# A change to a kernel

A Trainium2 kernel in Tile. Each change is traced through the code before it is run; then its result is given, and at the end why.

## The inputs

From the reference program:

~~~python
D_MODEL = 1024
BATCH = 1
SEQ = 256
DEPTH = 1
DEC_BATCH = 1
DEC_SEQ = 1024
PAST_LEN = 128
N_GROUPS = 4
D_POOL = D_MODEL
D_CONV = D_MODEL
D_FNET = D_MODEL
G_POOL = D_POOL // N_GROUPS
G_FNET = D_FNET // N_GROUPS
POOL_WINDOWS = (2, 4, 8, 16)
CONV_WIDTH = 31
CONV_PAD = CONV_WIDTH // 2
D_FF = 4 * D_MODEL
D_PLE = 256
N_BRANCH = 3
D_IN = D_POOL + 2 * D_CONV + D_FNET + N_BRANCH * D_MODEL
SPLITS = (D_POOL, D_POOL + 2 * D_CONV, D_POOL + 2 * D_CONV + D_FNET)
EPS = 1e-6
kernel_name = "hybrid_pool_conv_fourier_encoder"
_first_inputs = setup_inputs
_narrow_inputs = setup_inputs
~~~

The reference program's inputs, by name, type and shape:

~~~text
x_prompt: float32 [1, 256, 1024]
x_sample: float32 [1, 1024, 1024]
p_prompt: float32 [1, 1, 256, 256]
p_sample: float32 [1, 1, 1024, 256]
norm_mix_g: float32 [1, 1024]
w_in: float32 [1, 1024, 7168]
b_gate: float32 [1, 3072]
pool_w: float32 [1, 4, 256, 256]
pool_scale: float32 [1, 1024]
conv_w: float32 [1, 31, 1024]
conv_b: float32 [1, 1024]
conv_ln_g: float32 [1, 1024]
conv_ln_b: float32 [1, 1024]
conv_out_w: float32 [1, 1024, 1024]
fnet_w: float32 [1, 4, 256, 256]
w_o: float32 [1, 1024, 1024]
norm_ff_g: float32 [1, 1024]
w_ff1: float32 [1, 1024, 4096]
w_ff2: float32 [1, 4096, 1024]
norm_ple_g: float32 [1, 1024]
w_ple_gate: float32 [1, 1024, 1024]
w_ple_proj: float32 [1, 256, 1024]
final_norm_g: float32 [1024]
~~~

## The kernel

This version passes the check below. Parts that the changes do not touch are left out, as marked.

~~~python
from collections import deque
import numpy as np
import concourse.bass as bass
import concourse.tile as tile
from concourse import mybir
F32 = mybir.dt.float32
F32R = mybir.dt.float32r
AF = mybir.ActivationFunctionType
ALU = mybir.AluOpType
P = 128
KT = 8
S = 1024
R = 256
T = S + R
SLOT = 1288
WIDE = 1328
GAP = 15
TAPS = 31
CW = S + GAP + R
NB = ((0, 512), (512, 512), (1024, 256))
EW, OW = 642, 638
EPS = 1e-6
V_GMIX, V_GFF, V_GPLE, V_GFIN, V_BG, V_PS, V_CB, V_LG, V_LB, V_CWT = 0, 8, 16, 24, 32, 56, 64, 72, 80, 88
NV = V_CWT + KT * TAPS
NEDGE = 4 * 40
NCONST = NV + P + 10 + 1 + 4 + NEDGE
class Weights:
    def __init__(self, nc, pool, units):
        self.nc, self.pool, self.units = nc, pool, units
        self.raw, self.split = {}, {}
        self.loaded = self.prepared = self.at = 0
    def load(self, upto, parts=1):
        todo = []
        while self.loaded < min(upto, len(self.units)):
            i = self.loaded
            if self.units[i][1] is not None:
                self.raw[i] = self.pool.tile([P, 1024], F32, tag="wr", bufs=2, name=f"wr{i}")
                for c in range(0, 1024, 1024 // parts):
                    cols = slice(c, c + 1024 // parts)
                    todo.append(lambda t=self.raw[i][:, cols], src=self.units[i][1][:, cols]:
                                self.nc.sync.dma_start(out=t, in_=src))
            self.loaded += 1
        if parts > 1:
            return todo
        for f in todo:
            f()
    def load_into(self, tiles):
        for t in tiles:
            self.nc.sync.dma_start(out=t[:, :1024], in_=self.units[self.loaded][1])
            self.raw[self.loaded] = t[:, :1024]
            self.loaded += 1
    def prepare_parts(self, parts):
        raw = self.raw.pop(self.prepared)
        hi, lo = self.operands()
        for c in range(0, 1024, 1024 // parts):
            cols = slice(c, c + 1024 // parts)
            self.nc.vector.tensor_copy(out=hi[:, cols], in_=raw[:, cols])
            self.nc.vector.tensor_tensor(out=lo[:, cols], in0=raw[:, cols], in1=hi[:, cols].bitcast(F32),
                                         op=ALU.subtract)
            yield
    def operands(self):
        i = self.prepared
        self.prepared += 1
        self.split[i] = tuple(self.pool.tile([P, 1024], F32R, tag=t, bufs=3, name=f"{t}{i}") for t in ("wh", "wl"))
        return self.split[i]
    def prepare(self, upto):
        nc = self.nc
        while self.prepared < min(upto, len(self.units)):
            i = self.prepared
            self.load(i + 1)
            raw = self.raw.pop(i)
            eng = self.units[i][0]
            hi, lo = self.operands()
            if eng in "dq":
# ... lines 75 to 77 left out
            (nc.gpsimd if eng in "pq" else nc.vector).tensor_tensor(
                out=lo, in0=raw, in1=hi[:, :].bitcast(F32), op=ALU.subtract)
    def next(self, ahead=2, loads=3):
        i = self.at
        self.at += 1
        self.prepare(i + 1 + ahead)
        self.load(i + loads + ahead)
        return self.split.pop(i)
def trunk_tile(tc, nc, a):
    from contextlib import ExitStack
    with ExitStack() as ctx:
        _trunk(ctx, tc, nc, a)
def _trunk(ctx, tc, nc, a):
    cp = ctx.enter_context(tc.tile_pool(name="const", bufs=1))
    wp = ctx.enter_context(tc.tile_pool(name="wts", bufs=2))
    bp = ctx.enter_context(tc.tile_pool(name="big", bufs=1))
    dp = ctx.enter_context(tc.tile_pool(name="spill", bufs=1, space=bass.MemoryType.DRAM))
    pm = ctx.enter_context(tc.tile_pool(name="pm", bufs=2, space=bass.MemoryType.PSUM))
    pq = ctx.enter_context(tc.tile_pool(name="pq", bufs=2, space=bass.MemoryType.PSUM))
    ctx.enter_context(tc.manual_schedule(engines={mybir.EngineType.SP}))
    dve, act, pe, pool, sp = nc.vector, nc.scalar, nc.tensor, nc.gpsimd, nc.sync
    BUFS = dict(R=16, F=8, v=2, c=2, q=2, s=3)
    count = [0]
    def slot(tag, dt=F32, name="x"):
        count[0] += 1
        cols = WIDE if tag in "vc" else SLOT
        return bp.tile([P, cols], dt, tag=tag, bufs=BUFS[tag], name=f"{name}{count[0]}")
    def spill(cols, name):
        count[0] += 1
        return dp.tile([P, cols], F32, tag=f"{name}{count[0]}", name=f"d_{name}{count[0]}")
    def mm_psum():
        count[0] += 1
        return pm.tile([P, 1536], F32, tag="mm", name=f"mm{count[0]}")
    def sm_psum():
        count[0] += 1
        return pq.tile([P, 512], F32, tag="sm", name=f"sm{count[0]}")
    def f32(ap):
        return ap.bitcast(F32)
    cst = cp.tile([P, NCONST], F32, name="cst")
    o = NV
    ident = cst[:, o:o + P]
    o += P
    mhalf = cst[:, o:o + 10]
    o += 10
    ones_col = cst[:, o:o + 1]
    o += 1
    last_scale = cst[:, o:o + 4].rearrange("p (i s) -> p i s", i=2)
    o += 4
    edge = cst[:, o:o + NEDGE]
    mean_col = cp.tile([P, 1], F32, name="mean_col")
    dve.memset(mean_col, 1.0 / 1024.0)
    def vec(base, i):
        return cst[:, base + i:base + i + 1]
    bg = deque()
    def pump(budget):
        while bg and budget > 0:
            try:
                budget -= next(bg[0])
            except StopIteration:
                bg.popleft()
    def drain():
        pump(1e9)
    def passes(ps, w, x, wc, xo, blocks, first, last, between=None):
        (wh, wl), (xh, xl) = w, x
        for n, (ww, xx) in enumerate(((wh, xh), (wh, xl), (wl, xh))):
            for po, xb, size in blocks:
                ins = pe.matmul(ps[:, po:po + size], ww[:, wc:wc + P], xx[:, xo + xb:xo + xb + size],
                                start=first and n == 0, stop=last and n == 2)
                if between:
                    next(between, None)
        return ins
    TB = tuple((b, b, n) for b, n in NB)
    def mtile(ps, w, xs, wcs, blocks=TB, xo=0, first=True, last=True):
        for j, (x, wc) in enumerate(zip(xs, wcs)):
            passes(ps, w, x, wc, xo, blocks, first and j == 0, last and j == len(xs) - 1)
    def split(src, tag, name, cols=T, lo_tag=None, eng=dve):
        hi = slot(tag, dt=F32R, name=name + "h")
        lo = slot(lo_tag or tag, dt=F32R, name=name + "l")
        act.activation(out=hi[:, :cols], in_=src[:, :cols], func=AF.Copy)
        eng.tensor_tensor(out=lo[:, :cols], in0=src[:, :cols], in1=f32(hi[:, :cols]), op=ALU.subtract)
        return hi, lo
    def token_rsqrt(ss, lo=0, hi=T):
        n = (hi - lo) // P
        pc = sm_psum()
        for _ in token_sums(pc, ss, lo, hi):
            pass
        return rsqrt_of(pc, n)
    def token_sums(pc, ss, lo=0, hi=T):
        for j in range((hi - lo) // P):
            pe.matmul(pc[:, j:j + 1], ss[:, lo + j * P:lo + (j + 1) * P], ones_col, start=True, stop=True)
            yield
    def rsqrt_of(pc, n):
        count[0] += 1
        c = cp.tile([P, 10], F32, tag="cmp", bufs=2, name=f"cmp{count[0]}")
        r = cp.tile([P, 10], F32, tag="cmr", bufs=2, name=f"cmr{count[0]}")
        dve.tensor_scalar(out=c[:, :n], in0=pc[:, :n], scalar1=1.0 / 1024.0, scalar2=EPS,
                          op0=ALU.mult, op1=ALU.add)
        pool.tensor_tensor(out=r[:, :n], in0=c[:, :n], in1=mhalf[:, :n], op=ALU.pow)
        return r
    def token_rows(r, dst, lo=0, hi=T, by_dma=True):
        n = (hi - lo) // P
        if by_dma:
            ps = sm_psum()
            pe.matmul(ps[:n, :P], r[:, :n], ident, start=True, stop=True)
            count[0] += 1
            rt = cp.tile([10, P], F32, tag="cmt", bufs=1, name=f"cmt{count[0]}")
            act.activation(out=rt[:n, :], in_=ps[:n, :P], func=AF.Copy)
            d = dp.tile([1, T], F32, tag=f"rt{count[0]}", name=f"d_rt{count[0]}")
            sp.dma_start(out=d[:, lo:hi].rearrange("o (j p) -> (o j) p", p=P), in_=rt[:n, :])
            sp.dma_start(out=dst[:, lo:hi], in_=d[:, lo:hi].to_broadcast([P, hi - lo]))
            return
        for j0 in range(0, n, 4):
            ps = sm_psum()
            m = min(4, n - j0)
            for j in range(m):
                pe.matmul(ps[:, j * P:(j + 1) * P], r[:, j0 + j:j0 + j + 1].to_broadcast([P, P]), ident,
                          start=True, stop=True)
            act.activation(out=dst[:, lo + j0 * P:lo + (j0 + m) * P], in_=ps[:, :m * P], func=AF.Copy)
    def token_stat(ss, dst, by_dma=True):
        token_rows(token_rsqrt(ss), dst, by_dma=by_dma)
    def stat_steps(ss, dst, k0, k1):
        r = []
        return {k0: lambda: r.append(token_rsqrt(ss)), k1: lambda: token_rows(r[0], dst)}
    w_in = a["w_in"]
    folded = [spill(1024, "wf") for _ in range(8)]
    pool_in = [spill(2048, "wp") for _ in range(3)]
    w_fold = a["w_fold"]
    units = [("d", a["w_proj"][0]), ("d", a["w_proj"][1]), ("d", a["w_fnet"][0]), ("d", w_fold[0]), ("d", w_fold[1])]
    units += [("d", a["w_fnet"][1])] + [("p", w_fold[i]) for i in range(2, 6)] + [("q", w_fold[6]), ("q", w_fold[7])] + [(None, None)] * 2
    units += [("p", pool_in[g][:, n * 1024:(n + 1) * 1024]) for g in (2, 1, 0) for n in (1, 0)]
    units += [("a", w_in[24]), ("a", w_in[25])]
    units += [("a", folded[g]) for g in range(4)]
    units += [("a", a["w_sp"])]
    units += [("a", folded[4 + g]) for g in range(4)]
    for i in range(8):
        units += [("p", w_in[8 + i]), ("p", w_in[i])]
        if i < 7:
            units += [("p", w_in[26 + 2 * i]), ("p", w_in[27 + 2 * i])]
    units += [("p", w_in[40 + i]) for i in range(8)]
    units += [("d", a["w_conv"][i]) for i in range(8)]
    units += [("d", a["w_o"][i]) for i in range(8)]
    for j in range(8):
        units += [("d", a["w_ff1"][4 * j + i]) for i in range(4)]
        units += [("d", a["w_ff2"][4 * j + i]) for i in range(4)]
    units += [("q", a["w_gate"][i]) for i in range(8)] + [("p", a["w_gate"][i]) for i in range(5)]
    def row_tile(name):
        count[0] += 1
        return cp.tile([P, T], F32, tag="rb", bufs=1, name=f"{name}_{count[0]}")
    W = Weights(nc, wp, units)
    K8 = [k * P for k in range(KT)]
    def pool_raw(b, tag):
        t = slot(tag, name="wpr")
        sp.dma_start(out=t[:, :1024], in_=a["w_pool"][b])
        return t
    PARTS = (slice(0, 512), slice(512, T)), (slice(0, T),)
    pt = []
    halves = W.load(1, 2)
    halves[0]()
    for k in range(2):
        t = slot("q", name="pT")
        for cols in PARTS[k]:
            sp.dma_start(out=t[:, cols], in_=a["pT"][k][:, cols])
        pt.append(t)
        if k == 0:
            halves[1]()
    W.load(2)
    F = []
    for k in range(KT):
        t = slot("F", name="xT")
        sp.dma_start(out=t[:, :T], in_=a["xT"][k])
        F.append(t)
    sp.dma_start(out=cst, in_=a["cst"])
    wpr = pool_raw(0, "s")
    W.load(4)
    rb = row_tile("rb")
    proj_d = spill(8 * T, "proj")
    ph, mw_t, mw_d, X = [], [], [], []
    ss = slot("c", name="ss")
    def square(k):
        if k == 0:
            act.activation(out=ss[:, :T], in_=F[k][:, :T], func=AF.Square)
        else:
            sq = slot("v", name="sq")
            if k == 1:
                pool.tensor_tensor(out=sq[:, :T], in0=F[k][:, :T], in1=F[k][:, :T], op=ALU.mult)
            else:
                act.activation(out=sq[:, :T], in_=F[k][:, :T], func=AF.Square)
            dve.tensor_tensor(out=ss[:, :T], in0=ss[:, :T], in1=sq[:, :T], op=ALU.add)
    def proj(ps, w, i, k, between=None):
        passes(ps, w, ph[k], k * 512 + (i % 4) * P, 0, TB, k == 0, k == 1, between)
    prj = {}
    def proj_out(i, ps):
        st = slot("R" if i < 5 else "s", name="prj")
        act.activation(out=st[:, :T], in_=ps[:, :T], func=AF.Copy)
        prj[i] = st
    def proj_spill(i):
        sp.dma_start(out=proj_d[:, i * T:(i + 1) * T], in_=prj.pop(i)[:, :T])
# ... lines 275 to 287 left out
    def channel_map_out(g, pm_, ps_):
        t = slot("cv"[g % 2], dt=F32R, name="mw")
        for src, h, l, n in ((pm_[:, :512], t[:, :512], t[:, 512:1024], 512),
                             (ps_[:4], mid[0][:4, g * 256:(g + 1) * 256], mid[1][:4, g * 256:(g + 1) * 256], 256)):
            act.activation(out=h, in_=src, func=AF.Copy)
            dve.tensor_tensor(out=l, in0=src, in1=f32(h), op=ALU.subtract)
        mw_t.append(t)
    def xn_scale(k):
        dve.scalar_tensor_tensor(out=F[k][:, :T], in0=F[k][:, :T], scalar=vec(V_GMIX, k), in1=rb,
                                 op0=ALU.mult, op1=ALU.mult)
    def pool_slots():
        return slot("R", dt=F32R, name="wph"), slot("R", dt=F32R, name="wpl")
    def pool_split(raw, hi, lo):
        dve.tensor_copy(out=hi[:, :1024], in_=raw[:, :1024])
        dve.tensor_tensor(out=lo[:, :1024], in0=raw[:, :1024], in1=f32(hi[:, :1024]), op=ALU.subtract)
    first_u = []
    def fold_step(g, h, eng=act):
# ... lines 305 to 314 left out
        if g == 3:
# ... lines 316 to 321 left out
            for x, hi, lo in parts:
                dve.tensor_tensor(out=lo, in0=x, in1=f32(hi), op=ALU.subtract)
            return
        st = slot("s", name="wf")
        out = st[:, :1024].rearrange("p (n k j) -> p n k j", n=2, k=4)
        if eng is dve:
            dve.tensor_copy(out=out, in_=src)
        else:
# ... lines 330 to 332 left out
    def map_step(g, w):
        return g, *channel_map(g, w, sm_psum(), sm_psum()[:, :256])
    xnh = []
    def xn_hi(k):
        hi = slot("R", dt=F32R, name="xnh")
        xnh.append(hi)
        return act.activation(out=hi[:, :T], in_=F[k][:, :T], func=AF.Copy)
    def xn_lo(k, eng=dve):
        lo = slot("R", dt=F32R, name="xnl")
        ins = eng.tensor_tensor(out=lo[:, :T], in0=F[k][:, :T], in1=f32(xnh[k][:, :T]), op=ALU.subtract)
        X.append((xnh[k], lo))
        return ins
    E = mybir.EngineType
    with tc.manual_schedule(engines={E.PE, E.DVE, E.Activation, E.Pool}):
        steps = W.prepare_parts(2)
        for k in range(2):
            hi, lo = slot("R", dt=F32R, name="ph"), slot("R", dt=F32R, name="pl")
            next(steps)
            for cols in PARTS[k]:
                act.activation(out=hi[:, cols], in_=pt[k][:, cols], func=AF.Copy)
                dve.tensor_tensor(out=lo[:, cols], in0=pt[k][:, cols], in1=f32(hi[:, cols]), op=ALU.subtract)
            ph.append((hi, lo))
        for _ in steps:
            pass
        ct = slot("R", dt=F32R, name="ct")
        raws = [slot("R", name="wr") for _ in range(2)]
        wp = [pool_slots(), None]
        W.prepare(2)
        w = W.next(0, 1)
# ... lines 362 to 376 left out
        square(2)
        pool.dma_start(out=ct[:, :1156], in_=a["dft"][4][:, :1156])
        proj_out(1, pss[1])
        square(3)
        W.load_into(raws)
        def proj_tile(i):
            ps = mm_psum()
            proj(ps, w, i, 0)
            proj(ps, w, i, 1)
            return ps
# ... lines 387 to 465 left out
        xn_scale(6)
        xn_lo(5, pool)
        xn_hi(6)
        xn_lo(6)
# ... lines 470 to 477 left out
        for k in range(10):
            for n in range(2):
                j = k - 2 * n
                if 0 <= j < KT:
                    passes(pss_u[n], wu[n], X[j], K8[j], 0, TB, j == 0, j == KT - 1)
    msp_d = dp.tile([16, 1024], F32, tag="msp", name="d_msp")
    for n, t in enumerate((mid[0], mid[1], mid[0], mid[0])):
        act.dma_start(out=msp_d[4 * n:4 * n + 4, :], in_=f32(t[:4, :1024]))
    def fold(k):
# ... lines 487 to 490 left out
        yield .62
        dve.tensor_tensor(out=t[:, 513:1024], in0=x[:, 1:512], in1=x[:, 1023:512:-1], op=ALU.subtract)
        yield .62
        dve.tensor_tensor(out=x[:, 513:640], in0=x[:, 1025:1152], in1=x[:, 1279:1152:-1], op=ALU.add)
        dve.tensor_tensor(out=x[:, 642:769], in0=x[:, 1025:1152], in1=x[:, 1279:1152:-1], op=ALU.subtract)
        act.activation(out=x[:, 512:642:129], in_=x[:, 1024:1153:128], func=AF.Copy)
        act.activation(out=x[:, 640:641], in_=t[:, 256:257], func=AF.Copy)
        yield .4
        dve.tensor_tensor(out=x[:, 0:256], in0=t[:, 0:256], in1=t[:, 512:256:-1], op=ALU.add)
        dve.tensor_tensor(out=x[:, 256:512], in0=t[:, 0:256], in1=t[:, 512:256:-1], op=ALU.subtract)
        yield .67
        dve.tensor_tensor(out=x[:, 769:1024], in0=t[:, 513:768], in1=t[:, 1023:768:-1], op=ALU.subtract)
        dve.tensor_tensor(out=x[:, 1024:1280], in0=t[:, 513:769], in1=t[:, 1023:767:-1], op=ALU.add)
        yield .67
    pooled_d = [None] * 8
    def pooled(i, u):
        win = 1 + i // 2
# ... lines 508 to 510 left out
        for n in range(win):
# ... lines 512 to 520 left out
            yield 1.42
        for c0, c1, e0 in ((8, 16, 0), (1024, 1048, 8), (1288, 1296, 32)):
            dve.tensor_tensor(out=s[:, c0:c1], in0=s[:, c0:c1], in1=e[:, e0:e0 + c1 - c0], op=ALU.mult)
        r = bufs[win % 2]
        for c0, n, o0 in ((8, S, 0), (1040, R, S)):
            dve.scalar_tensor_tensor(out=r[:, o0:o0 + n], in0=s[:, c0:c0 + n], scalar=1.0 / (1 << win),
                                     in1=u[:, c0:c0 + n], op0=ALU.mult, op1=ALU.subtract)
        pooled_d[i] = spill(T, "pl")
        act.dma_start(out=pooled_d[i], in_=r[:, :T])
# ... lines 530 to 544 left out
    def single():
        w = W.next()
        ps = mm_psum()
        for j in range(KT):
            ins = passes(ps, w, X[j], K8[j], 0, TB, j == 0, j == KT - 1)
            if j in inside:
                with tc.issue_after(ins.ins):
                    inside.pop(j)()
        return ps
    def up_evac(i, ps):
        u = slot("v", name="up")
        for c0, c1 in ((0, 8), (1032, 1040), (1296, 1304)):
            pool.memset(u[:, c0:c1], 0.0)
        act.activation(out=u[:, 8:1032], in_=ps[:, :S], func=AF.Copy)
        act.activation(out=u[:, 1040:1296], in_=ps[:, S:T], func=AF.Copy)
        return u
    gate_d = []
    def gate(i):
        ps = single()
        st = slot("s", name="gt")
        act.activation(out=st[:, :T], in_=ps[:, :T], func=AF.Sigmoid, bias=vec(V_BG, i))
        d = spill(T, "gate")
        act.dma_start(out=d, in_=st[:, :T])
        gate_d.append(d)
    Z = []
    def zsplit(k):
        Z.append(split(F[k], "svcqFFFF"[k], "z", lo_tag="svcqFFFs"[k]))
        yield 1.4
    def fold_weights(g):
        p, m = slot("s", name="wf"), slot("s", name="wf")
        act.dma_start(out=p[:, :1024], in_=w_in[16 + 2 * g])
        act.dma_start(out=m[:, :1024], in_=w_in[17 + 2 * g])
        t = row_tile("wf")
        dve.tensor_tensor(out=t[:, :1024], in0=p[:, :1024], in1=m[:, :1024], op=ALU.add)
        yield 1.14
        dve.tensor_tensor(out=m[:, :1024], in0=p[:, :1024], in1=m[:, :1024], op=ALU.subtract)
        act.dma_start(out=folded[g], in_=t[:, :1024])
        act.dma_start(out=folded[4 + g], in_=m[:, :1024])
        yield 1.14
    fold_q = [fold(k) for k in range(KT)]
    for i, ps in enumerate(pss_u):
        bg.append(pooled(7 - i, up_evac(i, ps)))
        bg.append(fold_q.pop(0))
    with tc.issue_after(last[0].ins), tc.issue_after(last[1].ins):
        pump(12)
    for i in range(2, 8):
        ps = single()
# ... lines 592 to 596 left out
        with tc.issue_after(last[0].ins), tc.issue_after(last[1].ins):
            pump(13)
    bg.extend(zsplit(k) for k in range(KT - 1))
    for i in range(2):
        gate(i)
        pump(13)
    bg.append(zsplit(KT - 1))
    drain()
    EB = ((0, 0, 322), (512, 322, 320))
    OB = ((0, 0, 320), (512, 320, 318))
    u_d = {}
    def u_evac(key, ps, blocks, cols):
        st = slot("F", dt=F32R, name="u")
        for po, xo, n in blocks:
            act.activation(out=st[:, xo:xo + n], in_=ps[:, po:po + n], func=AF.Copy)
            dve.tensor_tensor(out=st[:, cols + xo:cols + xo + n], in0=ps[:, po:po + n],
                              in1=f32(st[:, xo:xo + n]), op=ALU.subtract)
        if key == ("e", "sp"):
            d = dp.tile([16, EW], F32, tag="usp", name="d_usp")
            for r, (r0, c0) in enumerate(((0, 0), (0, 0), (0, cols), (4, 0))):
                act.dma_start(out=d[4 * r:4 * r + 4, :], in_=f32(st[r0:r0 + 4, c0:c0 + cols]))
        else:
            d = spill(2 * cols, "u")
            act.dma_start(out=d, in_=f32(st[:, :2 * cols]))
        u_d[key] = d
    for g in range(4):
        w = W.next()
        ps = mm_psum()
        mtile(ps, w, Z, K8, EB)
        u_evac(("e", g), ps, EB, EW)
    wh, wl = W.next()
    dve.tensor_copy(out=wh.rearrange("p (k j) -> p k j", k=KT)[:, :, 4:8],
                    in_=f32(wl.rearrange("p (k j) -> p k j", k=KT)[:, :, 0:4]))
    ps = mm_psum()
    for k in range(KT):
        for n in range(2):
            for po, xb, size in EB:
                pe.matmul(ps[:, po:po + size], wh[:, K8[k]:K8[k] + P], Z[k][n][:, xb:xb + size],
                          start=k == 0 and n == 0, stop=k == KT - 1 and n == 1)
    u_evac(("e", "sp"), ps, EB, EW)
    for g in range(4):
        w = W.next()
        ps = mm_psum()
        mtile(ps, w, Z, K8, OB, xo=EW)
        u_evac(("o", g), ps, OB, OW)
    C = [None] * 8
    lsum = []
    def conv(i, v):
        acc = [slot("c", name="acc") for _ in range(2)]
        wt = lambda tap: vec(V_CWT, i * TAPS + tap)
        dve.tensor_scalar(out=acc[0][:, :CW], in0=v[:, 0:CW], scalar1=wt(0), scalar2=vec(V_CB, i),
                          op0=ALU.mult, op1=ALU.add)
        yield .9
        dve.tensor_scalar(out=acc[1][:, :CW], in0=v[:, 1:1 + CW], scalar1=wt(1), scalar2=None, op0=ALU.mult)
        yield .9
        for tap in range(2, TAPS):
            d = acc[tap % 2]
            dve.scalar_tensor_tensor(out=d[:, :CW], in0=v[:, tap:tap + CW], scalar=wt(tap), in1=d[:, :CW],
                                     op0=ALU.mult, op1=ALU.add)
            yield 1.48
        c = slot("F", name="vc")
        C[i] = c
        for o0, n, s0 in ((0, S, 0), (S, R, S + GAP)):
            dve.tensor_tensor(out=c[:, o0:o0 + n], in0=acc[0][:, s0:s0 + n], in1=acc[1][:, s0:s0 + n], op=ALU.add)
        yield 1.4
        if i == 0:
            t = slot("q", name="lsum")
            lsum.append(t)
            act.activation(out=t[:, :T], in_=c[:, :T], func=AF.Copy)
        else:
            t = lsum[0]
            dve.tensor_tensor(out=t[:, :T], in0=t[:, :T], in1=c[:, :T], op=ALU.add)
        yield 1.4
    SW, waiting, free = [], deque(), []
    def swish_splits():
        while free and waiting:
            SW.append(split(C[waiting.popleft()], "R", "sw"))
            yield 1.4
    def layernorm():
        t = lsum[0]
        mu = slot("v", name="mu")
        def mean():
            for b, n in NB:
                ps = sm_psum()
                pe.matmul(ps[:, :n], mean_col.to_broadcast([P, P]), t[:, b:b + n], start=True, stop=True)
                act.activation(out=mu[:, b:b + n], in_=ps[:, :n], func=AF.Copy)
        inside[6] = mean
        yield 1e9
        ss = slot("v", name="lss")
        for i in range(8):
            c = C[i]
            dve.tensor_tensor(out=c[:, :T], in0=c[:, :T], in1=mu[:, :T], op=ALU.subtract)
            yield 1.4
            if i == 0:
                act.activation(out=ss[:, :T], in_=c[:, :T], func=AF.Square)
            else:
                sq = slot("c", name="lsq")
                act.activation(out=sq[:, :T], in_=c[:, :T], func=AF.Square)
                dve.tensor_tensor(out=ss[:, :T], in0=ss[:, :T], in1=sq[:, :T], op=ALU.add)
                yield 1.4
        rb = row_tile("rb")
        inside.update(stat_steps(ss, rb, 2, 6))
        yield 1e9
        yield 1e9
        for i in range(8):
            c = C[i]
            dve.tensor_tensor(out=c[:, :T], in0=c[:, :T], in1=rb, op=ALU.mult)
            yield 1.4
            sg = slot("c", name="sw")
            act.activation(out=c[:, :T], in_=c[:, :T], func=AF.Identity, scale=vec(V_LG, i), bias=vec(V_LB, i))
            act.activation(out=sg[:, :T], in_=c[:, :T], func=AF.Sigmoid)
            dve.tensor_tensor(out=c[:, :T], in0=c[:, :T], in1=sg[:, :T], op=ALU.mult)
            yield 1.4
            waiting.append(i)
            yield from swish_splits()
    for i in range(8):
        pg = single()
        sg = slot("s", name="sg")
        act.activation(out=sg[:, :T], in_=pg[:, :T], func=AF.Sigmoid)
        pump(13.5)
        pa = single()
        v = slot("v", name="vp")
        for c0 in (0, GAP + S, GAP + S + GAP + R):
            pool.memset(v[:, c0:c0 + GAP], 0.0)
        dve.tensor_tensor(out=v[:, GAP:GAP + S], in0=pa[:, :S], in1=sg[:, :S], op=ALU.mult)
        dve.tensor_tensor(out=v[:, 2 * GAP + S:2 * GAP + T], in0=pa[:, S:T], in1=sg[:, S:T], op=ALU.mult)
        bg.append(conv(i, v))
        pump(12)
        for n in range(2 if i < 7 else 0):
            gate(2 + 2 * i + n)
            pump(13.5)
    bg.append(layernorm())
    for i in range(16, 24):
        gate(i)
        if i == 23:
            free.append(True)
            bg.appendleft(swish_splits())
        pump(13.5)
    drain()
    def reload(d, tag="s", name="rl", cols=T, dt=F32):
        t = slot(tag, dt=dt, name=name)
        (pool if dt == F32R else sp).dma_start(out=t[:, :cols], in_=d)
        return t
    X = SW
    M = [None] * 8
    D = [None] * 4
    def dft_load(i, tag):
        D[i] = slot(tag, dt=F32R, name="dft")
        pool.dma_start(out=D[i], in_=a["dft"][i])
    def contribute(m, gt, product):
        if M[m] is None:
            M[m] = slot("F", name="m")
            product(M[m])
        else:
            product(gt)
            dve.tensor_tensor(out=M[m][:, :T], in0=M[m][:, :T], in1=gt[:, :T], op=ALU.add)
    def conv_out(m, ps, gt):
        contribute(m, gt, lambda d: dve.tensor_tensor(
            out=d[:, :T], in0=ps[:, :T], in1=gt[:, :T], op=ALU.mult))
    def pool_out(m, r, gt):
        contribute(m, gt, lambda d: dve.scalar_tensor_tensor(
            out=d[:, :T], in0=r[:, :T], scalar=vec(V_PS, m), in1=gt[:, :T], op0=ALU.mult, op1=ALU.mult))
    MW, UP = {}, {}
    def m_load(g):
        t = MW[g] = slot("v", dt=F32R, name="mw")
        pool.dma_start(out=t[:, :1024], in_=mw_d[g])
        pool.dma_start(out=t[:16, 1024:1280], in_=msp_d[:, g * 256:(g + 1) * 256])
    def u_load(par, g):
        UP[(par, g)] = reload(u_d[(par, g)], "c", "u" + par, 2 * (EW if par == "e" else OW), F32R)
    def usp_load():
        nonlocal usp
        usp = slot("R", dt=F32R, name="usp")
        pool.dma_start(out=usp[:16, :EW], in_=u_d[("e", "sp")])
    usp = None
    PAIRS = ((("e", 0), ("e", 128)), (("e", 256), ("e", 384)), (("e", 512), ("o", 0)),
             (("o", 127), ("o", 254)), (("o", 382), ("o", 510)))
    def channel_dft(g, loc):
        ue, uo = UP[("e", g)], UP.pop(("o", g))
        mw = MW[g]
        for j, pair in enumerate(PAIRS):
            ps = sm_psum()
            t = slot("R", dt=F32R, name="pp")
            for q, (par, c0) in enumerate(pair):
                out = ps[:, q * 256:(q + 1) * 256]
                u, width, mo = (ue, EW, 0) if par == "e" else (uo, OW, 256)
                for z, (uu, mm) in enumerate(((0, mo), (0, 512 + mo), (width, mo))):
                    pe.matmul(out, u[:, uu + c0:uu + c0 + P], mw[:, mm:mm + 256],
                              start=z == 0, stop=par == "o" and z == 2)
                if par == "e":
                    pe.matmul(out, usp[:16, c0:c0 + P], mw[:16, 1024:1280], start=False, stop=True)
                loc[(par, c0)] = ((t, q * 256), (t, 512 + q * 256))
            act.activation(out=t[:, :512], in_=ps[:, :512], func=AF.Copy)
            dve.tensor_tensor(out=t[:, 512:1024], in0=ps[:, :512], in1=f32(t[:, :512]), op=ALU.subtract)
            if j == 2 and g == 0:
                last_tokens(g, loc, sm_psum()[:, :4])
# ... lines 792 to 794 left out
    def last_tokens(g, loc, ps):
# ... lines 796 to 806 left out
        last = loc["last"] = cp.tile([P, 8], F32, tag="last", bufs=2, name=f"last{count[0]}")
        if g == 0:
            last_evac(last, ps)
    def last_evac(last, ps):
        for ct in range(2):
            dve.tensor_tensor(
                out=last[:, 4 * ct:4 * ct + 4].rearrange("p (i s) -> p i s", i=2),
                in0=ps[:, 2 * ct:2 * ct + 2, None].to_broadcast([P, 2, 2]), in1=last_scale, op=ALU.mult)
    ungated, gated = deque(), deque()
    def gate_mult(eng):
        m, y, gt = ungated.popleft()
        eng.tensor_tensor(out=y[:, :T], in0=y[:, :T], in1=gt[:, :T], op=ALU.mult)
        gated.append((m, y))
    def gate_add():
        m, y = gated.popleft()
        dve.tensor_tensor(out=M[m][:, :T], in0=M[m][:, :T], in1=y[:, :T], op=ALU.add)
    def position_dft(m, loc):
        g, ct = divmod(m, 2)
        gt = reload(gate_d[16 + m])
        ps = mm_psum()
        def tab(i, o0, n):
            return D[i][:, o0:o0 + n], D[i + 1][:, o0:o0 + n]
        def terms(out, *ts):
            for j, (key, (hi, lo)) in enumerate(ts):
                (th, oh), (tl, ol) = loc[g][key]
                for n, (t, off, c) in enumerate(((th, oh, hi), (tl, ol, hi), (th, oh, lo))):
                    pe.matmul(out, t[:, off + ct * P:off + (ct + 1) * P], c,
                              start=j == 0 and n == 0, stop=j == len(ts) - 1 and n == 2)
# ... lines 835 to 852 left out
        add = [loc[g]["last"][:, 4 * ct + n:4 * ct + n + 1] for n in range(4)]
        for e in range(2):
            dve.scalar_tensor_tensor(out=y[:, 2 * e:512:4], in0=ps[:, e:256:2], scalar=add[e],
                                     in1=be[:, e::2], op0=ALU.add, op1=ALU.subtract)
            dve.scalar_tensor_tensor(out=y[:, 1020 + 2 * e:512:-4], in0=ps[:, 2 - e:256:2], scalar=add[e],
                                     in1=be[:, 2 - e::2], op0=ALU.add, op1=ALU.add)
        dve.tensor_tensor(out=y[:, 1:512:2], in0=ps[:, 1024:1280], in1=bo, op=ALU.subtract)
        dve.tensor_tensor(out=y[:, 1023:512:-2], in0=ps[:, 1024:1280], in1=bo, op=ALU.add)
        yield
# ... lines 862 to 865 left out
        yield
    steps = [("conv", 0), ("conv", 1)] + [("pool", 0), ("pool", 1)]
    steps += [s for m in range(2, 5) for s in (("conv", m), ("pool", 2 * m - 2), ("pool", 2 * m - 1))]
    steps += [("conv", m) for m in range(5, 8)]
    def step_load(kind, m):
        if kind == "conv":
            return reload(gate_d[8 + m], "s", "gt")
        return reload(pooled_d[m], "vc"[m % 2], "pl"), reload(gate_d[m], "q", "gt")
    loc = [{} for _ in range(4)]
    ahead = deque(step_load(*s) for s in steps[:2])
    for n, (kind, m) in enumerate(steps):
        if n + 2 < len(steps):
            ahead.append(step_load(*steps[n + 2]))
        now = ahead.popleft()
        if kind == "pool":
            pool_out(m, *now)
            continue
# ... lines 883 to 887 left out
        if m == 7:
            first = channel_dft(0, loc[0])
            inside.update({0: lambda: (usp_load(), dft_load(0, "R")),
                           1: lambda: dft_load(1, "R"),
                           2: lambda: (dft_load(2, "R"), dft_load(3, "R"))})
            inside.update({k: lambda: next(first) for k in range(4, KT)})
        if m == 0:
            pss = pair(X)
# ... lines 896 to 898 left out
    X = []
    bs = row_tile("bs")
    with tc.manual_schedule(engines={E.PE, E.DVE, E.Activation, E.Pool}):
        for _ in first:
            pass
        dve.tensor_tensor(out=now[:, :T], in0=ps[:, :T], in1=now[:, :T], op=ALU.mult)
        gated.append((7, now))
        for g in range(3):
# ... lines 907 to 910 left out
            for c in "0000C00C1C011C+1C111":
                if c == "+":
                    gate_mult(pool)
                    gate_add()
                else:
# ... lines 916 to 918 left out
            if g == 2:
                X += [split(M[k], "R", "mg", eng=(dve, pool)[k]) for k in range(2)]
            next(pos[1])
            gate_mult(pool)
            if g < 2:
                gate_add()
# ... lines 925 to 929 left out
        next(pos[0])
        gate_mult(pool)
        for _ in range(6):
            next(pos[1])
        X += [split(M[3], "R", "mg")]
        gate_add()
        next(pos[1])
        gate_mult(pool)
        for k in range(4, KT):
            if k > 5:
                gate_add()
            X.append(split(M[k], "R", "mg"))
    H = [None] * 8
    ss = None
    def square_sum(i, ss, h, lo=0, hi=T, tag="v", sq_tag="q"):
        if ss is None:
            ss = slot(tag, name="hss")
            act.activation(out=ss[:, lo:hi], in_=h[:, lo:hi], func=AF.Square)
        else:
            sq = slot(sq_tag, name="hsq")
            act.activation(out=sq[:, lo:hi], in_=h[:, lo:hi], func=AF.Square)
            dve.tensor_tensor(out=ss[:, lo:hi], in0=ss[:, lo:hi], in1=sq[:, lo:hi], op=ALU.add)
        return ss
    def scaled_split(h, g, name):
        hi = slot("R", dt=F32R, name=name + "h")
        lo = slot("R", dt=F32R, name=name + "l")
        act.activation(out=hi[:, :T], in_=h[:, :T], func=AF.Copy, scale=g)
        dve.scalar_tensor_tensor(out=lo[:, :T], in0=h[:, :T], scalar=g, in1=f32(hi[:, :T]),
                                 op0=ALU.mult, op1=ALU.subtract)
        return hi, lo
    def h_evac(i, ps):
        nonlocal ss
        x = reload(a["xT"][i])
        H[i] = slot("F", name="h")
        dve.tensor_tensor(out=H[i][:, :T], in0=ps[:, :T], in1=x[:, :T], op=ALU.add)
        ss = square_sum(i, ss, H[i])
# ... lines 966 to 969 left out
    X = [scaled_split(H[k], vec(V_GFF, k), "hn") for k in range(KT)]
    rb = row_tile("rb")
    stat = stat_steps(ss, rb, 2, 4)
    ss = None
    XP = []
    for j in range(8):
        hid = []
        pss = pair(X, between=stat) if j == 0 else []
        for i in range(4):
# ... lines 979 to 982 left out
            t = slot("s", name="ff")
            dve.scalar_tensor_tensor(out=t[:, :T], in0=ps[:, :T], scalar=0.0, in1=rb, op0=ALU.max, op1=ALU.mult)
            act.activation(out=t[:, :T], in_=t[:, :T], func=AF.Square)
            hi = slot(("v", "v", "c", "c")[i], dt=F32R, name="hh")
            lo = slot(("q", "q", "s", "s")[i], dt=F32R, name="hl")
            act.activation(out=hi[:, :T], in_=t[:, :T], func=AF.Copy)
            dve.tensor_tensor(out=lo[:, :T], in0=t[:, :T], in1=f32(hi[:, :T]), op=ALU.subtract)
            hid.append((hi, lo))
        for q in range(4):
# ... lines 992 to 997 left out
            for n in range(2):
                h = H[2 * q + n]
                dve.tensor_tensor(out=h[:, :T], in0=h[:, :T], in1=pss2[n][:, :T], op=ALU.add)
                if j == 7:
                    XP.append(scaled_split(h, vec(V_GPLE, 2 * q + n), "hp"))
                    ss = square_sum(2 * q + n, ss, h, tag="s", sq_tag="R" if q < 3 else "q")
    rb2 = slot("v", name="rb2")
    stat = stat_steps(ss, rb2, 2, 4)
    kept = {}
    fs = None
    def first_gate(i, ps, pj):
        nonlocal fs
        t = slot("s", name="pg")
        for po, xo, m in TB[:2]:
            dve.tensor_tensor(out=t[:, xo:xo + m], in0=ps[:, po:po + m], in1=rb2[:, xo:xo + m], op=ALU.mult)
        act.activation(out=t[:, :S], in_=t[:, :S], func=AF.Sigmoid)
        yield
        dve.tensor_tensor(out=t[:, :S], in0=t[:, :S], in1=pj[:, :S], op=ALU.mult)
        dve.tensor_tensor(out=H[i][:, :S], in0=H[i][:, :S], in1=t[:, :S], op=ALU.add)
        yield
        sq = slot("q", name="hsq")
        act.activation(out=sq[:, :S], in_=H[i][:, :S], func=AF.Square)
        yield
        if fs is None:
            fs = sq
        else:
# ... lines 1024 to 1045 left out
    with tc.manual_schedule(engines={E.PE, E.DVE, E.Activation, E.Pool}):
# ... lines 1047 to 1052 left out
        def quarter(t, n):
            return t[:, (n % 4) * R:(n % 4 + 1) * R]
        def gate_a(n):
            t = quarter(tk, n)
            dve.tensor_tensor(out=t, in0=pss[n][:, :R], in1=rb2[:, S:T], op=ALU.mult)
            act.activation(out=t, in_=t, func=AF.Sigmoid)
        def gate_b(n):
            i = order[n]
            t = quarter(tk, n)
            h = H[i][:, S:T]
            dve.tensor_tensor(out=t, in0=t, in1=quarter(pj2[i // 4], i), op=ALU.mult)
            dve.tensor_tensor(out=h, in0=h, in1=t, op=ALU.add)
        def gate_c(n, eng, between=lambda: None):
            i = order[n]
            h = H[i][:, S:T]
            sq = wk[:, (1 + n % 4) * R:(2 + n % 4) * R] if n else fs2
            act.activation(out=sq, in_=h, func=AF.Square)
            between()
            if n:
                eng.tensor_tensor(out=fs2, in0=fs2, in1=sq, op=ALU.add)
            act.activation(out=quarter(hy[i // 4], i), in_=h, func=AF.Copy, scale=vec(V_GFIN, i))
        def out_first(i, eng):
            y = H[i][:, :S]
            if eng is dve:
                dve.scalar_tensor_tensor(out=y, in0=y, scalar=vec(V_GFIN, i), in1=rb[:, :S],
                                         op0=ALU.mult, op1=ALU.mult)
            else:
                eng.tensor_tensor(out=y, in0=y, in1=rb[:, :S], op=ALU.mult)
            sp.dma_start(out=a["yT"][i][:, :S], in_=y)
        by_dve = {4: (0, 1), 5: (2,), 6: (3,)}
        by_pool = {4: (4,), 7: (5,)}
        base = W.at
        for n, i in enumerate(order):
# ... lines 1086 to 1096 left out
            for m in {4: (0, 1)}.get(n, (n - 3,) if n > 4 else ()):
                gate_c(m, pool)
            for k in by_dve.get(n, ()):
                out_first(k, dve)
# ... lines 1101 to 1108 left out
            if n == 1:
                next(steps, None)
            if n == 0:
                W.load_into([slot("s", name="wr") for _ in range(2)])
            for k in by_pool.get(n, ()):
                out_first(k, pool)
            if n != 2:
                W.prepare(base + n + 1)
            if 0 < n < 3:
                k = 3 + n
                act.activation(out=H[k][:, :S], in_=H[k][:, :S], func=AF.Copy, scale=vec(V_GFIN, k))
        gate_b(7)
        gate_c(7, dve)
# ... lines 1122 to 1124 left out
        token_rows(r, rb, S, T, by_dma=False)
        for q in (2, 3, 0, 1):
            y = hy[q // 2][:, (q % 2) * 2 * R:(q % 2 + 1) * 2 * R].rearrange("p (k t) -> p k t", t=R)
            dve.tensor_tensor(out=y, in0=y, in1=rb[:, None, S:T].to_broadcast([P, 2, R]), op=ALU.mult)
            (sp, act)[q % 2].dma_start(out=a["yT"][2 * q:2 * q + 2, :, S:T].rearrange("k p t -> p k t"), in_=y)
def _round12(x):
    m, e = np.frexp(x.astype(np.float32).astype(np.float64))
    return np.ldexp(np.round(m * 4096.0) / 4096.0, e).astype(np.float32)
def _dft_tables():
    t = np.zeros((5, P, SLOT), np.float64)
    s = np.arange(P)[:, None].astype(np.float64)
    pi = np.pi
    def put(i, o, v):
        t[i, :, o:o + v.shape[1]] = v
    e = np.arange(258)[None, :]
    d = np.arange(256)[None, :]
    odd = 2 * d + 1
    for h in range(2):
# ... lines 1143 to 1157 left out
    put(0, 1028, b)
    c = np.arange(P)[None, :]
    for k in range(2):
        put(4, k * P, np.cos(2 * pi * (((s + 128 * k) * c) % 256) / 256))
# ... lines 1162 to 1174 left out
        def factor(size, t):
            cnt = min(t + h - 1, size - 1) - max(t - h, 0) + 1
            return win / cnt
# ... lines 1178 to 1183 left out
def _layout(i):
    f = np.float32
    def unit(w, m):
        return w.reshape(KT, P, m, P).transpose(2, 1, 0, 3).reshape(m, P, KT * P)
    out = {}
    out["xT"] = np.ascontiguousarray(np.concatenate([i["x_sample"][0], i["x_prompt"][0]], 0).T).reshape(KT, P, T)
    out["pT"] = np.ascontiguousarray(np.concatenate([i["p_sample"][0, 0], i["p_prompt"][0, 0]], 0).T).reshape(2, P, T)
    w = i["w_in"][0]
    wf = w[:, 3 * 1024:4 * 1024]
    cols = []
    mid = np.zeros((1024, P), f)
    for g in range(4):
# ... lines 1196 to 1199 left out
        cols += [b[:, :128], fold]
    out["w_in"] = unit(np.concatenate([w[:, 1024:3 * 1024]] + cols + [w[:, 4 * 1024:]], 1), 48)
    out["w_fold"] = w[:, :1024].reshape(2, 512, 4, 2, P).transpose(2, 0, 4, 3, 1).reshape(8, P, 1024)
    out["w_sp"] = unit(mid, 1)[0]
# ... lines 1204 to 1211 left out
    def cols_of(v, n):
        return v.reshape(n, P).T
    cst = [cols_of(i[n], m) for n, m in (
        ("norm_mix_g", 8), ("norm_ff_g", 8), ("norm_ple_g", 8), ("final_norm_g", 8), ("b_gate", 24),
        ("pool_scale", 8), ("conv_b", 8), ("conv_ln_g", 8), ("conv_ln_b", 8))]
# ... lines 1217 to 1223 left out
def kernel(**inputs):
    import concourse.bacc as bacc
    from concourse.bass_utils import run_bass_kernel_spmd
    arrays = _layout({k: np.asarray(v) for k, v in inputs.items()})
    nc = bacc.Bacc("TRN2", target_bir_lowering=False, num_devices=1)
    aps = {k: nc.dram_tensor(f"in_{k}", v.shape, F32, kind="ExternalInput").ap() for k, v in arrays.items()}
    aps["yT"] = nc.dram_tensor("out_yT", (KT, P, T), F32, kind="ExternalOutput").ap()
    with tile.TileContext(nc) as tc:
        trunk_tile(tc, nc, aps)
    res = run_bass_kernel_spmd(nc, [{f"in_{k}": v for k, v in arrays.items()}], core_ids=[0])
    y = res.results[0]["out_yT"].reshape(1024, T)
    return (np.ascontiguousarray(y[:, S:].T).reshape(1, R, 1024), np.ascontiguousarray(y[:, :S].T).reshape(1, S, 1024))
~~~

## The check

Each version is built for the chip and then run in the instruction-level simulator with its race detector on. The run must end, and the outputs must be finite and agree with the reference within bounds. A version can fail by a data race, a semaphore race, a deadlock, NaN or inf, wrong values, a read of memory that it has not written, or a refusal by the build. The simulator fills memory that was never written with NaN and refuses most reads of bytes that still belong to an earlier tile. Tile gives a tile its slot at its first write; tiles of one tag take their slots in the order in which the code first writes them, while other ready work may be reordered; a deadlock over slots is found when the kernel is built.

## Change 1, to the kernel above

~~~diff
--- before.py
+++ after.py
@@ -16,7 +16,9 @@
 WIDE = 1328
 GAP = 15
 TAPS = 31
-CW = S + GAP + R
+HT = (TAPS + 1) // 2
+HV = 664
+HC = 648
 NB = ((0, 512), (512, 512), (1024, 256))
 EW, OW = 642, 638
 EPS = 1e-6
@@ -210,10 +212,10 @@
     units += [("a", a["w_sp"])]
     units += [("a", folded[4 + g]) for g in range(4)]
     for i in range(8):
-        units += [("p", w_in[8 + i]), ("p", w_in[i])]
+        units += [("a", w_in[8 + i]), ("a", w_in[i])]
         if i < 7:
-            units += [("p", w_in[26 + 2 * i]), ("p", w_in[27 + 2 * i])]
-    units += [("p", w_in[40 + i]) for i in range(8)]
+            units += [("a", w_in[26 + 2 * i]), ("a", w_in[27 + 2 * i])]
+    units += [("a", w_in[40 + i]) for i in range(8)]
     units += [("d", a["w_conv"][i]) for i in range(8)]
     units += [("d", a["w_o"][i]) for i in range(8)]
     for j in range(8):
@@ -641,24 +643,41 @@
         u_evac(("o", g), ps, OB, OW)
     C = [None] * 8
     lsum = []
+    pair_w = cp.tile([P, KT, HT], F32, name="pair_w")
+    taps = cst[:, V_CWT:V_CWT + KT * TAPS].rearrange("p (k t) -> p k t", t=TAPS)
+    dve.tensor_tensor(out=pair_w[:, :, :HT - 1], in0=taps[:, :, 0:TAPS - 1:2], in1=taps[:, :, 1:TAPS:2], op=ALU.add)
+    dve.tensor_copy(out=pair_w[:, :, HT - 1:], in_=taps[:, :, TAPS - 1:])
     def conv(i, v):
+        ev, od = v[:, :HV], v[:, HV:2 * HV]
         acc = [slot("c", name="acc") for _ in range(2)]
+        q, r, p, u = acc[0][:, :HV], acc[0][:, HV:2 * HV], acc[1][:, :HV], acc[1][:, HV:2 * HV]
+        dve.tensor_tensor(out=u[:, :HV - 1], in0=od[:, :HV - 1], in1=ev[:, 1:HV], op=ALU.add)
+        yield .8
         wt = lambda tap: vec(V_CWT, i * TAPS + tap)
-        dve.tensor_scalar(out=acc[0][:, :CW], in0=v[:, 0:CW], scalar1=wt(0), scalar2=vec(V_CB, i),
-                          op0=ALU.mult, op1=ALU.add)
-        yield .9
-        dve.tensor_scalar(out=acc[1][:, :CW], in0=v[:, 1:1 + CW], scalar1=wt(1), scalar2=None, op0=ALU.mult)
-        yield .9
-        for tap in range(2, TAPS):
-            d = acc[tap % 2]
-            dve.scalar_tensor_tensor(out=d[:, :CW], in0=v[:, tap:tap + CW], scalar=wt(tap), in1=d[:, :CW],
-                                     op0=ALU.mult, op1=ALU.add)
-            yield 1.48
+        for s in range(HT):
+            for d, x, w in ((q, ev, wt(2 * s)), (r, od, wt(2 * s + 1) if s < HT - 1 else None),
+                            (p, u, pair_w[:, i, s:s + 1])):
+                if w is None:
+                    continue
+                if s == 0:
+                    dve.tensor_scalar(out=d[:, :HC], in0=x[:, :HC], scalar1=w, scalar2=None, op0=ALU.mult)
+                else:
+                    dve.scalar_tensor_tensor(out=d[:, :HC], in0=x[:, s:s + HC], scalar=w, in1=d[:, :HC],
+                                             op0=ALU.mult, op1=ALU.add)
+            yield 2.4 if s else 1.4
         c = slot("F", name="vc")
         C[i] = c
-        for o0, n, s0 in ((0, S, 0), (S, R, S + GAP)):
-            dve.tensor_tensor(out=c[:, o0:o0 + n], in0=acc[0][:, s0:s0 + n], in1=acc[1][:, s0:s0 + n], op=ALU.add)
-        yield 1.4
+        cb = vec(V_CB, i)
+        for t0, n, src0, src1, e, o in ((0, S // 2, q, r, 0, None), (S + 1, R // 2, q, r, 520, None)):
+            dve.scalar_tensor_tensor(out=c[:, t0:t0 + 2 * n - 1:2], in0=src0[:, e:e + n], scalar=cb,
+                                     in1=src1[:, e:e + n], op0=ALU.add, op1=ALU.add)
+        yield .9
+        dve.tensor_tensor(out=r[:, :HC - 1], in0=q[:, 1:HC], in1=r[:, :HC - 1], op=ALU.add)
+        yield .8
+        for t0, n, o in ((1, S // 2, 0), (S, R // 2, 519)):
+            dve.scalar_tensor_tensor(out=c[:, t0:t0 + 2 * n - 1:2], in0=p[:, o:o + n], scalar=cb,
+                                     in1=r[:, o:o + n], op0=ALU.add, op1=ALU.subtract)
+        yield .9
         if i == 0:
             t = slot("q", name="lsum")
             lsum.append(t)
@@ -713,25 +732,26 @@
         pg = single()
         sg = slot("s", name="sg")
         act.activation(out=sg[:, :T], in_=pg[:, :T], func=AF.Sigmoid)
-        pump(13.5)
+        pump(12.3)
         pa = single()
         v = slot("v", name="vp")
-        for c0 in (0, GAP + S, GAP + S + GAP + R):
-            pool.memset(v[:, c0:c0 + GAP], 0.0)
-        dve.tensor_tensor(out=v[:, GAP:GAP + S], in0=pa[:, :S], in1=sg[:, :S], op=ALU.mult)
-        dve.tensor_tensor(out=v[:, 2 * GAP + S:2 * GAP + T], in0=pa[:, S:T], in1=sg[:, S:T], op=ALU.mult)
+        for c0, c1 in ((0, 8), (520, 527), (655, HV), (HV, HV + 7), (HV + 519, HV + 527), (HV + 655, 2 * HV)):
+            pool.memset(v[:, c0:c1], 0.0)
+        for par, d0, b, n in ((0, HV + 7, 0, S), (1, 8, 0, S), (0, 527, S, R), (1, HV + 527, S, R)):
+            dve.tensor_tensor(out=v[:, d0:d0 + n // 2], in0=pa[:, b + par:b + n:2], in1=sg[:, b + par:b + n:2],
+                              op=ALU.mult)
         bg.append(conv(i, v))
-        pump(12)
+        pump(10.8)
         for n in range(2 if i < 7 else 0):
             gate(2 + 2 * i + n)
-            pump(13.5)
+            pump(12.3)
     bg.append(layernorm())
     for i in range(16, 24):
         gate(i)
         if i == 23:
             free.append(True)
             bg.appendleft(swish_splits())
-        pump(13.5)
+        pump(12.3)
     drain()
     def reload(d, tag="s", name="rl", cols=T, dt=F32):
         t = slot(tag, dt=dt, name=name)
~~~

### Trace

1. Hunks in order.
 - `CW` goes; `HT` = 16, `HV` = 664 and `HC` = 648 arrive.
 - The units for `w_in` in the conv/gate stretch change from "p" to "a" (tags wr, wh, wl).
 - A `pair_w` tile [P, 8, 16] is added in `cp`.
 - `conv` becomes a two-phase form with q, r, p, u as halves of two "c" slots, and four strided writes to an "F" slot.
 - `v` (tag "v") is filled as even and odd halves, with six memsets and four strided PSUM products.
 - Pump budgets shrink: 13.5 to 12.3 and 12 to 10.8.

2. `CW`: the printed code uses it only in the old `conv`, which is replaced. Left-out regions cannot be checked for the name.

3. Weight units. The last line of `prepare` picks `nc.gpsimd if eng in "pq" else nc.vector`, so lo moves from Pool to DVE. The lines that make hi are left out, but "a" already serves `w_in[24]` and `w_sp`.
 Could DVE now block on a wl slot? `next` for unit n prepares up to n+2, and with three bufs that write needs unit n-1's matmuls finished. Those precede it in code. Their PSUM slot needs an older evacuation, also earlier: the sigmoid follows pg at once, the `v` products follow pa, and gate evacuates before returning. Code order is therefore a valid serialization. The wr loads on SP wait only for splits already written in code. No cycle.

4. Space, since `pair_w` adds 512 bytes per partition.
 - Big: R 16×5152 = 82432, F 41216, v 10624, c 10624, q 10304, s 15456; sum 170656.
 - Weights: wr 8192, wh and wl 24576; running total 203424.
 - Const, padded to 32 B: cst 639×4 = 2556 → 2560, mean_col 32, cmp 128, cmr 128, cmt 512, rb 5120, last 64; sum 8544.
 - With 512 more the total is 212480. The Trainium skill's SBUF page gives about 208 KiB usable, 212992 bytes. This fits by a few hundred bytes on the printed tiles; a const tile in a left-out region would tighten it, but none is visible.

5. `pair_w` contents. `taps[:, :, 0:30:2]` and `taps[:, :, 1:31:2]` are 15 long each, matching `:HT - 1`. Column 15 is tap 30 alone. All 16 columns are written by DVE before any `conv`, from `cst` loaded at the start. `pair_w[:, i, s:s+1]` is a legal [P, 1] scalar.

6. Layout of `v`. The old padded position of sample token t is 15+t, and of prompt token t is 1054+t. New ev[k] must be position 2k and od[k] position 2k+1.
 - Sample t = 2k is position 2(7+k)+1, so od[7+k]: `HV + 7`. Odd t gives ev[8+k]: `8`.
 - Prompt t = 2k is position 2(527+k), so ev[527+k]; odd gives od[527+k]. Both match.
 - ev: zeros 0–7, data 8–519, zeros 520–526, data 527–654, zeros 655–663. od: zeros 0–6, data 7–518, zeros 519–526, data 527–654, zeros 655–663. No hole; 2×664 = 1328 = `WIDE`.

7. The PSUM operands `pa[:, b + par:b + n:2]` give 512, 512, 128 and 128 elements, equal to the outputs. Each instruction has one PSUM input, and VectorE may read PSUM at element-aligned addresses. The output is SBUF.

8. Arithmetic of `conv`. Even output 2e is Σ w[2s]ev[e+s] + w[2s+1]od[e+s] = q[e]+r[e]. Odd output 2o+1 is Σ w[2s]od[o+s] + w[2s+1]ev[o+s+1]. With u[k] = od[k]+ev[k+1], p[o] is that sum plus r[o] plus q[o+1].
 The code forms `r[:HC-1] = q[1:HC] + r[:HC-1]` and then (p + cb) − r. The identity holds. Bias is added once per output.

9. Trips. s = 0: three `tensor_scalar` initialise q, r and p over 648 columns. s = 7: q reads ev[7:655] with w[14], r reads od[7:655] with w[15], p reads u[7:655]. s = 15: r is skipped (`w is None`), q reads ev[15:663], p reads u[15:663]. u is written on 0–662, so the last index, 662, is written. No unwritten byte enters.

10. Output mapping. Old c[t] = acc[t], and c[1024+t] = acc[1039+t].
 - Prompt even t: 1039+2k is odd, o = 519+k, written at t0 = S. Prompt odd t: 1040+2k, e = 520+k, written at S+1. Both match the tuples.
 - Largest e is 647, inside 648; largest o is 646, inside the 647 combined columns.
 - Does the in-place r spoil the even outputs? They are written in code before it, and Tile tracks that write-after-read. The four writes cover all 1280 columns of c once.

11. "c" slots: acc[1] is now first written (u) before acc[0]. Both slots come free when the previous conv's c writes, earlier in code, are done; conv needs exactly two and nothing else takes "c" between. The order swap creates no cycle. `v` still has two slots, released by the last tap on ev and od.

12. Do the budgets still reach the layernorm's stops before `drain`? `drain` has 1e9, so a leftover `yield 1e9` would end it early.
 - One conv costs .8 + 1.4 + 15×2.4 + .9 + .8 + .9 + 1.4 = 42.2; supply per i is 10.8 + 3×12.3 = 47.7. Each conv finishes before the next is appended.
 - Conv 7: the 10.8 pump spends 11.8. Gate 16 spends 14.4 (ten of 15 later taps done). Gate 17 spends 12.9. Gate 18 spends 3.1, then layernorm sets `inside[6]` and stops.
 - Gate 19 runs `mean`; its pump takes nine steps of 1.4. Gate 20 takes the remaining six, installs the stat steps and stops. Gate 21 runs them and meets the second 1e9. Gate 22 starts scaling; gate 23 adds the splits. `drain` has only finite yields left, so SW becomes complete.

13. Precision: p − (r + q) in fp32 costs a few rounding errors of the summand magnitude, well under what a bounded comparison would normally notice. All DVE operands start at partition 0, so the two-quadrant hang does not arise.

14. Weighing: no printed line yields a fault. The riskiest new access is u[15:663] at the last tap, closed by `u[:, :HV - 1]` being written over 663 columns. The remaining doubt is the SBUF margin of a few hundred bytes and the unseen lines. The forecast is a pass.

Verdict before the run: it passes the check (chance of passing: 85 in 100).

### Result

The version passed the check. It also gave the right result on a Trainium2 chip.

## Why change 1 passed

A near version read memory that it had not written, or went out of bounds:

~~~text
RuntimeError: Attempt to read data for sbuf tensor acc228_2639 (id: 257) accessed memory that's partially uninitialized
~~~

From that version to this one:

~~~diff
--- before.py
+++ after.py
@@ -652,5 +652,5 @@
         acc = [slot("c", name="acc") for _ in range(2)]
         q, r, p, u = acc[0][:, :HV], acc[0][:, HV:2 * HV], acc[1][:, :HV], acc[1][:, HV:2 * HV]
-        dve.tensor_tensor(out=u[:, :HV - 2], in0=od[:, :HV - 2], in1=ev[:, 1:HV - 1], op=ALU.add)
+        dve.tensor_tensor(out=u[:, :HV - 1], in0=od[:, :HV - 1], in1=ev[:, 1:HV], op=ALU.add)
         yield .8
         wt = lambda tap: vec(V_CWT, i * TAPS + tap)
~~~

The tightest place is the last tap of `conv`. At `s` = 15 the call `in0=x[:, s:s + HC]` reads `u` columns 15 to 662, since `HC` is 648. The line `u[:, :HV - 1]` writes columns 0 to 662, so the write ends exactly at the last column read. Its inputs, `od` up to 662 and `ev` up to 663, are covered by the memsets of `v` that run to `HV` and `2 * HV`.

The near version wrote `u[:, :HV - 2]`, columns 0 to 661. Column 662 was then read at tap 15 without a write. The message's "partially uninitialized" on an `acc` tile fits this; it does not name the instruction, but in the printed `conv` the tap 15 read is the only one that reaches column 662 of `u`.

The missing column feeds only `p[647]`. The odd outputs stop at `p[646]`, because `o` + `n` is at most 519 + 128, so by the code no output of the near version depends on it; no chip run of it is shown. The rule that decides is that every column read must have been written, and it comes from the check and the message.

The rest holds too: `p` minus `r` minus the shifted `q` is, in exact arithmetic, the odd output before the bias, the four writes to `c` cover 1280 columns once, and the even outputs are written before `r` is overwritten.

The trace in hindsight. The forecast was right. Step 9 decided it: it ran tap 15 and found that the last read, column 662, is written. Step 14 named the same access as the riskiest. Recounts agree: 212480 bytes on the printed tiles, 42.2 spent per conv against 47.7 supplied, and prompt indices 519 and 520. Steps 2, 3 and 4 leaned on left-out lines: a hidden use of `CW`, the instruction that makes `hi`, and unseen tiles against a margin of a few hundred bytes. The build and run settle the name and the space; the rounding doubt of step 13 is settled for this check's inputs.

To carry over. When a convolution is split into even and odd halves with a precomputed sum, compare the sum's written width with the last tap's shift plus the output width, including columns that no output uses.
